# A change to a kernel

A Trainium2 kernel in raw Bass. Each change is traced through the code before it is run; then its result is given, and at the end why.

## The inputs

From the reference program:

~~~python
D_MODEL = 1024
BATCH = 1
SEQ = 1024
DEPTH = 1
CONV_WIDTH = D_MODEL // 2
RWKV_WIDTH = D_MODEL - CONV_WIDTH
RWKV_HEAD = 64
RWKV_HEADS = RWKV_WIDTH // RWKV_HEAD
CONV_K = 31
DECAY_LORA = 64
A_LORA = 64
GATE_LORA = 160
D_FF = 2816
FFN_CONV_K = 3
N_RWKV_IN = 3 * RWKV_WIDTH + DECAY_LORA + A_LORA + GATE_LORA
N_IN = 2 * CONV_WIDTH + N_RWKV_IN
RWKV_SPLITS = (RWKV_WIDTH, 2 * RWKV_WIDTH, 3 * RWKV_WIDTH,
               3 * RWKV_WIDTH + DECAY_LORA, 3 * RWKV_WIDTH + DECAY_LORA + A_LORA)
RMS_EPS = 1e-6
LN_EPS = 1e-5
LNX_EPS = 64e-5
DEPTH_2 = 2
HEAD_DIM = 64
ATTN_WIDTH = D_MODEL
N_Q_HEADS = ATTN_WIDTH // HEAD_DIM
N_KV_HEADS = N_Q_HEADS // 4
Q_PER_KV = N_Q_HEADS // N_KV_HEADS
KV_WIDTH = N_KV_HEADS * HEAD_DIM
WINDOW = 128
ATTN_BLOCK = 128
D_INNER = D_MODEL
SSM_HEAD_DIM = 64
N_SSM_HEADS = D_INNER // SSM_HEAD_DIM
N_SSM_GROUPS = 2
SSM_HEADS_PER_GROUP = N_SSM_HEADS // N_SSM_GROUPS
D_STATE = 128
CONV_WIDTH_2 = 4
CHUNK = 128
RMS_EPS_2 = 1e-5
def setup_inputs(seed=0):
    out = dict(first_inputs(seed))
    for name, value in second_inputs(seed + 1).items():
        if name != "x":
            out[name + "_2"] = value
    return out
def setup_inputs(seed=0):
    import zlib
    import numpy as np
    out = dict(_drawn_inputs(seed))
    spreads = {}
    factors = {'mix_post_g': 3.131,
     'conv_dw_b': 6.601,
     'conv_ln_g': 3.947,
     'conv_ln_b': 8.0,
     'w2': 4.409,
     'k_k': 4.347,
     'k_a': 3.777,
     'lnx_g': 5.781,
     'lnx_b': 8.0,
     'ffn_pre_g': 2.762,
     'ffn_post_g': 3.897,
     'ffn_dw_b': 6.919,
     'conv_b_2': 5.768,
     'd_skip_2': 2.752,
     'ssm_norm_w_2': 8.0,
     'sinks_2': 5.386}
    for name, (base, spread) in spreads.items():
        noise = np.random.default_rng([zlib.crc32(name.encode()), seed]).standard_normal(out[name].shape)
        drawn = base * np.exp(spread * noise) if base else spread * noise
        out[name] = __import__('jax').numpy.asarray(drawn.astype(out[name].dtype))
    for name, factor in factors.items():
        out[name] = (out[name] * factor).astype(out[name].dtype)
    return out
~~~

## The kernel

This version passes the check below. Parts that the changes do not touch are left out, as marked.

~~~python
from collections import namedtuple
from contextlib import ExitStack
import numpy as np
import concourse.bass as bass
from concourse import mybir
F32 = mybir.dt.float32
F32R = mybir.dt.float32r
ACT = mybir.ActivationFunctionType
ALU = mybir.AluOpType
AX = mybir.AxisListType.X
P = 128
T = 1024
D = 1024
TT = T // P
KT = D // P
# ... lines 16 to 20 left out
HD = 64
RH = CW // HD
LORA = 64
GLORA = 160
CH = 64
BLK = 16
D_FF = 2816
FT = D_FF // P
# ... lines 29 to 33 left out
DI = 1024
SH = DI // HD
SG = 2
# ... lines 37 to 39 left out
XT = XBC // P
# ... lines 41 to 85 left out
def alloc(m, ctx, name, shape, dtype=F32):
    m.tensors += 1
    return ctx.enter_context(m.nc.sbuf_tensor(f"{name}_sb{m.tensors}", shape, dtype))
# ... lines 89 to 94 left out
        self.ctx = ExitStack()
# ... lines 96 to 101 left out
    m.PS = m.ctx.enter_context(nc.psum_tensor("PS", [P, 8, 512], F32))
# ... lines 103 to 106 left out
    m.small = sb("small", [P, 64])
# ... lines 108 to 110 left out
    m.const = lambda name: m.consts[:, CONSTS[name][0]:CONSTS[name][0] + CONSTS[name][1]]
# ... lines 112 to 128 left out
class AdaRows:
    signals = "k_in0 k_in1 k_in2 k_in3 k_in4 k_in5 k_in6 k_in7 rows rows_out columns biased"
    def __init__(self, m, s, sub, slots, bank, row):
        self.m, self.s, self.sub, self.slots, self.bank, self.row = m, s, sub, slots, bank, row
        self.k_in = [s.k_in0, s.k_in1, s.k_in2, s.k_in3, s.k_in4, s.k_in5, s.k_in6, s.k_in7]
    def load(self, sp, k):
        at = 3 * D * self.sub
# ... lines 136 to 153 left out
    def finish(self, dve):
        m, s, i = self.m, self.s, self.sub
        dve.wait_ge(s.rows, 2)
        both = m.small[:, 32:32 + 2 * KT]
        turned = m.PS[:, self.bank, :].rearrange("p (c g a) -> p g c a", c=4, g=4)[:, :, :, 0]
# ... lines 159 to 168 left out
class NormedIn:
# ... lines 170 to 177 left out
        self.rstd, self.eps = m.small[:, TT:2 * TT], m.small[:, 2 * TT:2 * TT + 1]
        self.sums = m.small[:, 0:TT]
# ... lines 180 to 184 left out
    def sync(self, sp, first_weights=None):
# ... lines 186 to 198 left out
    def bank(self, n):
# ... lines 200 to 223 left out
    def scalar(self, act):
# ... lines 225 to 230 left out
        for k in range(TT):
# ... lines 232 to 236 left out
            nc.scalar.activation(self.rstd[:, k:k + 1], self.sums[:, k:k + 1], ACT.Sqrt, scale=1.0 / D,
                                 bias=self.eps).then_inc(s.rooted, 1)
# ... lines 239 to 241 left out
        for n in range(2 * KT):
            scale, shift = self.scale_shift(n)
# ... lines 244 to 246 left out
    def vector(self, dve):
# ... lines 248 to 257 left out
        for n in range(2 * KT):
            scale, shift = self.scale_shift(n)
# ... lines 260 to 276 left out
def half_product(m, pe, WH, WL, HH, HL, bank, half, ready=None):
# ... lines 278 to 284 left out
def in_projection(m, MIX, RKQ, V, LO, WA, G2, HH, HL, h):
    nc, t, PS = m.nc, m.t, m.PS
    with ExitStack() as ctx:
# ... lines 288 to 359 left out
        def _(act):
            h.scalar(act)
            act.wait_ge(s.om, 1)
            for n, (kind, i) in enumerate(jobs):
# ... lines 364 to 376 left out
                else:
                    r = rows((kind, i))
                    nc.scalar.activation(LO[0:r, i], bank2(m, pair(n), r), ACT.Identity,
                                         scale=om[0:r, 12 + i:13 + i]).then_inc(s.part, 1)
# ... lines 381 to 420 left out
def mixing_operands(m, MIX, RKQ, LO, WA, GM, G2, A, CS, PC, bonus, LB):
    nc, t, PS = m.nc, m.t, m.PS
    QW = 2 * P
    SLOTS = 3
    with ExitStack() as ctx:
# ... lines 426 to 442 left out
        eps = m.small[:, 0:1]
        both = m.small[:, 32:32 + 2 * KT]
# ... lines 445 to 472 left out
        def _(pe):
# ... lines 474 to 477 left out
            def spread(n, q, src, sem, count):
# ... lines 479 to 582 left out
        def _(act):
# ... lines 584 to 591 left out
            def exps(q):
# ... lines 593 to 647 left out
        def _(dve):
# ... lines 649 to 702 left out
            turned = PS[:, 5, :].rearrange("p (c g a) -> p g c a", c=4, g=4)[:, :, :, 0]
# ... lines 704 to 720 left out
def rwkv_recurrence(m, RKQ, V, A, PC, LO, G2, bonus, MIX, LB):
    nc, t, PS = m.nc, m.t, m.PS
    with ExitStack() as ctx:
# ... lines 724 to 731 left out
        S = alloc(m, ctx, "state", [P, 3, CT, HD])
        st = alloc(m, ctx, "stats", [P, 2, 4, RH])
# ... lines 734 to 779 left out
        count, filled, emptied, before, last_in, done = {"act": 0, "dve": 0}, {}, {}, {}, {}, 0
# ... lines 781 to 797 left out
        half = lambda c: slice(c * CH, (c + 1) * CH)
# ... lines 799 to 805 left out
        def _(pe):
# ... lines 807 to 814 left out
            for k, g, name, eng, banks in plan:
# ... lines 816 to 942 left out
                elif name == "YX":
                    pe.wait_ge(s.pe, filled[k, g, "S1"])
                    for f in range(CT):
                        for c in range(2):
                            last = pe.matmul(PS[half(c), b0, hcol(2 * f + 1 - c)], RKQ[feat(1 - c), f, chunk(c)],
                                             state(k, c)[feat(1 - c), f], start=False, stop=True,
                                             skip_group_check=True)
# ... lines 950 to 958 left out
        def _(act):
# ... lines 960 to 967 left out
            def turned(key, b0):
                act.wait_ge(s.pe, filled[key])
                nc.scalar.copy(MIX_Y[:, :, unit_cols(key[0])], PS[:, b0, :].rearrange("p (q c) -> p q c", q=CT)
                               ).then_inc(s.act, 1)
# ... lines 972 to 1015 left out
        def _(pool):
# ... lines 1017 to 1026 left out
            ident = m.const("ident_heads").unsqueeze(1).to_broadcast([P, RH, CH])
# ... lines 1028 to 1044 left out
        def _(dve):
# ... lines 1046 to 1069 left out
            for k, g, name, eng, banks in plan:
# ... lines 1071 to 1096 left out
                elif name == "MT":
                    ident = m.const("ident_heads").unsqueeze(1).unsqueeze(1).to_broadcast([P, 2, CT, HD])
# ... lines 1099 to 1117 left out
def out_projection(m, tiles, w, GM, X, dst):
    nc, t, PS = m.nc, m.t, m.PS
    with ExitStack() as ctx:
# ... lines 1121 to 1130 left out
        ss, rstd, eps = m.small[:, 0:TT], m.small[:, TT:2 * TT], m.small[:, 2 * TT:2 * TT + 1]
# ... lines 1132 to 1174 left out
        def _(act):
            def part(n):
# ... lines 1177 to 1179 left out
                if q >= CT and not g:
                    i = q - CT
                    nc.scalar.activation(tiles[q], tiles[q], ACT.Silu, scale=m.col("conv_ln_g", i),
                                         bias=m.col("conv_ln_b", i)).then_inc(s.gate, 1)
# ... lines 1184 to 1224 left out
def up_projection(m, MID, HH, HL, h):
    nc, t, PS = m.nc, m.t, m.PS
    with ExitStack() as ctx:
# ... lines 1228 to 1276 left out
        def _(act):
            h.scalar(act)
            with act.Fori(0, FT // 2) as i:
                for j in range(2):
                    act.wait_ge(s.mid, i * 2 + j + 1)
                    for c in range(2):
                        ch = i * 2 + (j + c * FT)
                        act.wait_ge(s.tile_done, i * 4 + 2 * j + c + 1 + 2)
                        nc.scalar.activation(Z[:, c], bank2(m, 2 * j + c), ACT.Identity,
                                             scale=col("ffn_w", i * 6 + (j + c * FT) * 3 + 2), bias=col("ffn_b", ch)
# ... lines 1287 to 1313 left out
def down_projection(m, MID, GM, src, dst, ahead):
    nc, t, PS = m.nc, m.t, m.PS
    SLOTS, LAST = 5, 4
    with ExitStack() as ctx:
# ... lines 1318 to 1328 left out
        ss, base, rstd, eps = (m.small[:, 2 * i * TT:2 * (i + 1) * TT] for i in range(4))
        eps = eps[:, 0:1]
# ... lines 1331 to 1347 left out
        def _(pool):
            for i in range(len(steps)):
# ... lines 1350 to 1354 left out
                nc.gpsimd.tensor_tensor(WL[:, i % SLOTS], RAW[:, i % 2], WH[:, i % SLOTS], ALU.subtract
                                        ).then_inc(s.split, 1)
        @block.tensor
        def _(pe):
# ... lines 1359 to 1364 left out
            for i in range(2 * FT - LAST):
                pe.wait_ge(s.split, i + 1)
                pe.wait_ge(s.low, i + 1)
                for k in range(TT):
                    if i == FT:
                        pe.wait_ge(s.moved, k + 1)
# ... lines 1371 to 1378 left out
            pe.wait_ge(s.split, 2 * FT)
# ... lines 1380 to 1385 left out
        def _(act):
            def high(i):
                if i >= SLOTS:
                    act.wait_ge(s.used, i - SLOTS + 1)
                nc.scalar.copy(MH[:, i % SLOTS], MID[:, steps[i][1]]).then_inc(s.high, 1)
            for i in range(FT):
                high(i)
            for k in range(TT):
                act.wait_ge(s.prod, k + 1)
                nc.scalar.copy(F[:, k], PS[:, k, :]).then_inc(s.moved, 1)
# ... lines 1396 to 1399 left out
            act.wait_ge(s.eps, 1)
            act.wait_ge(s.moved, TT)
            act.wait_ge(s.low, 2 * FT)
            junk = MID[:, TT, 0:NH]
            for k in range(TT):
                if k:
                    act.wait_ge(s.sq, k)
                nc.scalar.activation(junk, F[:, k], ACT.Square, accum_out=ss[:, k:k + 1]).then_inc(s.sq, 1)
            act.wait_ge(s.sq, TT)
            nc.scalar.activation(base[:, 0:TT], ss[:, 0:TT], ACT.Identity, scale=1.0 / D, bias=eps).then_inc(s.based, 1)
            act.wait_ge(s.based, 1)
            for k in range(TT):
# ... lines 1412 to 1416 left out
                nc.scalar.activation(rstd[:, k:k + 1], ss[:, TT + k:TT + k + 1], ACT.Sqrt, scale=1.0 / D,
                                     bias=base[:, k:k + 1]).then_inc(s.rooted, 1)
        @block.vector
        def _(dve):
            v = nc.vector
            v.memset(eps, RMS_EPS).then_inc(s.eps, 1)
            for i, (half, q) in enumerate(steps):
                dve.wait_ge(s.high, i + 1)
                v.tensor_tensor(ML[:, i % SLOTS], MID[:, q], MH[:, i % SLOTS], ALU.subtract).then_inc(s.low, 1)
            dve.wait_ge(s.x_in, 16)
            dve.wait_ge(s.moved, TT)
            dve.wait_ge(s.sq, TT)
            for k in range(TT):
                scaled = MID[:, TT + 1 + k % 2]
                dve.wait_ge(s.rooted, k + 1)
# ... lines 1432 to 1446 left out
class TurnedIn:
# ... lines 1448 to 1452 left out
    def tensor(self, pe, half):
        m, s = self.m, self.s
        for n in range(half * KT, half * KT + KT):
# ... lines 1456 to 1461 left out
            last.then_inc(s.turned, 1)
    def ready(self, pe, half, k):
        pe.wait_ge(self.s.low, half * KT + k + 1)
    def scalar(self, act):
        for n in range(2 * KT):
            act.wait_ge(self.s.turned, n + 1)
# ... lines 1468 to 1473 left out
class StepSizes:
# ... lines 1475 to 1480 left out
        self.sums, self.ends = m.PS[:, 0, 0:TT * SH], m.PS[:, 2, 0:TT * SH]
    def sync(self, sp):
        sp.dma_start(self.rows[:, 0], self.dt_bias.to_broadcast([P, SH])).then_inc(self.s.par_in, 16)
        sp.dma_start(self.rows[:, 1], self.a_log.to_broadcast([P, SH])).then_inc(self.s.par_in, 16)
    def scalar_raw(self, act):
# ... lines 1486 to 1491 left out
        nc.scalar.activation(self.tmp[:, 1], self.tmp[:, 0], ACT.Exp, scale=-1.0).then_inc(s.e, 1)
# ... lines 1493 to 1497 left out
    def scalar_ends(self, act):
# ... lines 1499 to 1503 left out
        act.wait_ge(s.turned, 1)
# ... lines 1505 to 1532 left out
    def tensor_sums(self, pe):
        pe.wait_ge(self.s.chain, 5 + 2 * 7 + 3)
        pe.matmul(self.sums, self.m.const("tri"), self.DA[:], start=True, stop=True).then_inc(self.s.sums, 1)
    def tensor_ends(self, pe):
        pe.wait_ge(self.s.acs, 1)
        pe.matmul(self.ends, self.m.const("minus_last"), self.NA[:], start=True, stop=True).then_inc(self.s.last, 1)
        pe.transpose(self.m.PS[:, 3, 0:TT * SH], self.NA[:], self.m.const("ident")).then_inc(self.s.turned, 1)
def projections_and_attention(m, layer, w, sinks, HH, HL, x, step, attn_d, xbc_d, gate_d, primed):
    nc, t, PS = m.nc, m.t, m.PS
    G4 = 4
    with ExitStack() as ctx:
        KH = alloc(m, ctx, "k", [P, 4, T])
        V = alloc(m, ctx, "v", [P, TT, KVW])
# ... lines 1546 to 1548 left out
        ST = alloc(m, ctx, "staged", [P, 2, T])
# ... lines 1550 to 1578 left out
        before = {job: sum(o[0] in ("xbc", "zs") for o in staged[:j] if slot[o] == slot[job])
# ... lines 1580 to 1589 left out
        def _(sp):
            step.sync(sp)
            sp.dma_start(SK[:], sinks.to_broadcast([P, QH])).then_inc(s.sink_in, 16)
            for n, (kind, i) in enumerate(jobs):
                if n >= 3:
                    sp.wait_ge(s.split, n - 2)
# ... lines 1596 to 1609 left out
        def _(pe):
            def half_tile(n, half):
                if half == 0:
                    pe.wait_ge(s.split, n + 1)
                    if n >= 2:
                        free(pe, n - 2)
                bank = 2 * pair(n) + half
# ... lines 1617 to 1640 left out
            def turn(u):
                g, nb = units[u]
                pe.wait_ge(s.probs, u + 1)
                for a in range(2):
                    if a == 0 and nb == 0:
                        pe.sem_inc(s.turned, 1)
# ... lines 1647 to 1651 left out
                    last.then_inc(s.turned, 1)
# ... lines 1653 to 1663 left out
            for n, job in enumerate(first):
# ... lines 1665 to 1668 left out
                if job[0] == "dt":
# ... lines 1670 to 1674 left out
                    last.then_inc(s.small, 1)
                if job == ("q", 0):
# ... lines 1677 to 1681 left out
                    last.then_inc(s.small, 1)
# ... lines 1683 to 1700 left out
        def _(pool):
            def split(n):
                raw = RAW[:, n % 3] if n else primed.raw
                if n:
                    pool.wait_ge(raw_in[n % 3], 16 * (n // 3 + (n % 3 > 0)))
                else:
                    pool.wait_ge(primed.ahead_in, 16)
                if n >= 2:
                    pool.wait_ge(s.tile, n - 1)
                nc.gpsimd.tensor_copy(WH[:, n % 2], raw).then_inc(s.wchain, 1)
                pool.wait_ge(s.wchain, n + 1)
                nc.gpsimd.tensor_tensor(WL[:, n % 2], raw, WH[:, n % 2], ALU.subtract).then_inc(s.split, 1)
# ... lines 1713 to 1723 left out
        def _(act):
# ... lines 1725 to 1732 left out
            def evacuate(n):
# ... lines 1734 to 1736 left out
                if kind in ("v", "dt", "xbc", "zs"):
                    st = ST[:, slot[kind, i]]
                    if before[kind, i]:
                        act.wait_ge(stage[slot[kind, i]], 16 * before[kind, i])
                    elif kind in ("dt", "xbc", "zs"):
                        act.wait_ge(s.small, 1 if kind == "dt" else 2)
# ... lines 1743 to 1754 left out
                elif kind in ("v", "dt"):
                    nc.scalar.copy(st, src).then_inc(s.act_free, 1)
                elif kind == "zs":
                    nc.scalar.activation(st, src, ACT.Silu).then_inc(s.act_free, 1)
                    act.wait_ge(s.act_free, act_jobs.index((kind, i)) + 1)
                    store((kind, i))
                else:
                    ch = layer * XT + i
                    nc.scalar.activation(st, src, ACT.Identity, bias=m.col("conv_b_2", ch),
                                         scale=m.col("conv_w_2", ch * CK2 + CK2 - 1)).then_inc(s.tap, 1)
# ... lines 1765 to 1772 left out
            def exps(u):
                g, nb = units[u]
                act.wait_ge(s.neg, u + 1)
                nc.scalar.activation(ES[:, u % 2], ES[:, u % 2], ACT.Exp).then_inc(s.exps, 1)
                for i in range(G4):
                    p = SC[:, u % 2, i, lo(nb):2 * P]
                    nc.scalar.activation(p, p, ACT.Exp, bias=NM[:, u % 2, i:i + 1],
                                         accum_out=DN[:, u % 2, i:i + 1]).then_inc(s.exps, 1)
            def move0(u):
# ... lines 1782 to 1784 left out
                act.wait_ge(s.turned, 2 * u + 1)
# ... lines 1786 to 1789 left out
            for n in range(F - 1):
                evacuate(n)
                if jobs[n] == ("dt", 0):
                    act.wait_ge(s.small, 1)
                    nc.scalar.copy(V[:], PS[:, 0:4, :].rearrange("p a b -> p (a b)").rearrange(
                        "p (l c) -> p l c", l=TT)).then_inc(s.small_free, 1)
                if jobs[n] == ("q", 0):
                    act.wait_ge(s.small, 2)
# ... lines 1798 to 1819 left out
        def _(dve):
            do = Chain(dve, s.chain)
            v = nc.vector
            def bias(u):
# ... lines 1824 to 1827 left out
                if u >= 2:
                    dve.wait_ge(s.turned, 2 * (u - 1))
# ... lines 1830 to 1839 left out
            def move1(u):
                dve.wait_ge(s.turned, 2 * u + 2)
# ... lines 1842 to 1844 left out
            def inverse(u):
                dve.wait_ge(s.exps, 5 * u + 5)
                do(v.tensor_tensor(DN[:, u % 2], DN[:, u % 2], ES[:, u % 2], ALU.add))
                v.reciprocal(RD[:, u % 2], DN[:, u % 2]).then_inc(s.rden, 1)
            def taps(n):
# ... lines 1850 to 1853 left out
                ch, st = layer * XT + i, ST[:, slot[kind, i]]
                for tap in range(1, CK2):
                    ins = v.scalar_tensor_tensor(out=st[:, tap:T], in0=bank2(m, pair(n))[:, 0:T - tap],
                                                 scalar=m.col("conv_w_2", ch * CK2 + CK2 - 1 - tap),
                                                 in1=st[:, tap:T], op0=ALU.mult, op1=ALU.add)
# ... lines 1859 to 1861 left out
            def gate(u):
# ... lines 1863 to 1873 left out
            for u in range(N + 1):
                if u < N:
                    bias(u)
# ... lines 1877 to 1880 left out
                if u:
                    taps(F + u - 1)
                    gate(u - 1)
def state_space_and_mix(m, layer, d_skip, xbc_d, gate_d, rows_d, attn_d, y_d, src, w, ln_g, ln_b, dst, ahead,
                        DT, A, NA, EI, DE, CD):
    nc, t, PS, X = m.nc, m.t, m.PS, m.HT
    GW = DI // SG
    SLOTS, WS = 3, 9
    UNITS, FREE = 4 * TT, 2 * TT + 2
    with ExitStack() as ctx:
        RS = alloc(m, ctx, "inverse_rms", [P, 2, HD])
        XB = alloc(m, ctx, "xbc", [P, 2, XT, P])
        ZS = alloc(m, ctx, "z_gate", [P, KT, P])
        YT = alloc(m, ctx, "y_turned", [P, 2, KT, P])
        E = alloc(m, ctx, "decays", [P, SLOTS, SH, P])
        XDT = alloc(m, ctx, "x_dt", [P, DI])
        XDE = alloc(m, ctx, "x_dt_decayed", [P, DI])
# ... lines 1898 to 1904 stand in the diff
        AL = alloc(m, ctx, "attn_low", [P, 2, KT, P], F32R)
        RAW = alloc(m, ctx, "w_raw", [P, 4, NH])
        WH = alloc(m, ctx, "w_high", [P, WS, NH], F32R)
        WL = alloc(m, ctx, "w_low", [P, WS, NH], F32R)
        Y, S = YS[:, 0:2], YS[:, 2:4]
        raw = YS[:].rearrange("p a (b n) -> p (a b) n", n=NH)
        LN, junk = E[:, 2].rearrange("p (a h) n -> p a (h n)", a=2), XDT[:]
        sums = m.small[:, 0:2 * TT].rearrange("p (a b) -> p a b", a=2)
# ... lines 1913 to 1919 stand in the diff
        x_in, aa_in, raw_in, y_out = [s.x_in0, s.x_in1, s.x_in2], [s.aa_in0, s.aa_in1], [s.raw0, s.raw1, s.raw2, s.raw3], [s.y_out0, s.y_out1]
        first_in = [s.first_in0, s.first_in1]
        block = ctx.enter_context(nc.Block())
# ... lines 1923 to 1932 stand in the diff
        def slot_empty(eng, i):
            j, q = (i - WS) // KT, (i - WS) % KT
            if q == KT - 1:
                eng.wait_ge(s.prod, TT * (j + 1))
            else:
                eng.wait_ge(s.piece, (KT - 1) * j + q + 1)
        heads = lambda pair: PS[:, pair, :].rearrange("p a (h c) -> p (a h) c", c=HD)
        tiles = lambda pair: PS[:, pair, :].rearrange("p a (b c) -> p (a b) c", b=4)
        chunk = lambda ap: ap.rearrange("k p t -> p k t")
        part = lambda h: slice(h % 2 * HD, (h % 2 + 1) * HD)
        turned = lambda h: PS[part(h), 2 + h // 8, h % 8 // 2 * P:(h % 8 // 2 + 1) * P]
        by_tile = lambda ap: ap.rearrange("p (k n) -> p k n", k=KT)
        @block.sync
        def _(sp):
            def rows(c):
                sp.dma_start(E[:, c % SLOTS], rows_d[c * SH:(c + 1) * SH].unsqueeze(0).to_broadcast([P, SH, P])
                             ).then_inc(row_in[c % SLOTS], 16)
            def rate_rows(c):
                if c >= 2:
                    sp.wait_ge(s.yo_out, c - 1)
                pairs = rows_d[c * SH:(c + 1) * SH].rearrange("(q a) t -> a q t", a=2)
                for a in range(2):
                    sp.dma_start(ER[part(a)], pairs[a:a + 1].to_broadcast([HD, KT, P])).then_inc(s.er_in, 16)
            def inputs(c):
                sp.dma_start(XB[:, c % 2], chunk(xbc_d[:, :, cols(c)])).then_inc(xb_in[c % 2], 16)
            def gates(c):
                if c:
                    sp.wait_ge(s.gate, c)
# ... lines 1961 to 1979 left out
            sp.dma_start(skip[:], d_skip.to_broadcast([P, SH])).then_inc(s.skip_in, 16)
# ... lines 1981 to 1992 left out
            residual(2)
            for c in range(TT):
                if c and c + 1 < TT:
                    rate_rows(c + 1)
                sp.wait_ge(s.yd, c + 1)
                if c + 3 < TT:
# ... lines 1999 to 2004 stand in the diff
                if c + 1 < TT:
                    gates(c + 1)
                for i in {0: range(KT + 4, WS + 4), 2: range(WS + 4, WS + KT + 4),
                          6: range(WS + KT + 4, WS + 2 * KT + 4)}.get(c, ()):
                    weights(i)
            store(TT - 1)
            sp.dma_start(LN[:, 0], ln_g.to_broadcast([P, D])).then_inc(s.ln_in, 16)
            sp.dma_start(LN[:, 1], ln_b.to_broadcast([P, D])).then_inc(s.ln_in, 16)
            if ahead:
                ahead.load(sp)
            for i in range(WS + 2 * KT + 4, 4 * KT):
# ... lines 2016 to 2021 left out
        def _(pe):
            pieces = [(u, q) for u in range(UNITS) for q in range(KT)]
            def fill(n):
                for _ in range(n):
                    u, q = pieces.pop(0)
                    k = u % TT
# ... lines 2028 to 2034 stand in the diff
                            pe.wait_ge(s.wfirst, i + 1)
                        else:
                            pe.wait_ge(s.wsplit, i - KT + 1)
                    for a, b in ((AH, WH), (AH, WL), (AL, WH)):
                        last = pe.matmul(PS[:, bank(u), :], a[:, u % 2, q], b[:, i % WS],
                                         start=q == 0 and a is AH and b is WH, stop=q == KT - 1 and a is AL)
# ... lines 2041 to 2044 left out
            def b_and_cb(c):
                pe.wait_ge(xb_in[c % 2], 16 * (c // 2 + 1))
                if c:
                    pe.wait_ge(s.moved, c)
                    pe.wait_ge(s.cb, c)
                for g in range(SG):
                    pe.transpose(PS[:, B_BANK, g * P:(g + 1) * P], XB[:, c % 2, KT + g], m.const("ident"))
                for g in range(SG):
                    last = pe.matmul(PS[:, B_BANK, (2 + g) * P:(3 + g) * P], XB[:, c % 2, KT + g],
                                     XB[:, c % 2, KT + SG + g], start=True, stop=True)
                last.then_inc(s.b, 1)
            def x_turned(c):
                if c:
                    pe.wait_ge(s.st_out, c)
                for q in range(KT):
                    last = pe.transpose(PS[:, q // 4, (q % 4) * P:(q % 4 + 1) * P], XB[:, c % 2, q], m.const("ident"))
                last.then_inc(s.x, 1)
            def from_state(c):
                pe.wait_ge(s.st_out, c)
                pe.wait_ge(s.y, c)
                for h in range(SH):
                    last = pe.matmul(turned(h), S[:, c % 2, h * HD:(h + 1) * HD], XB[:, c % 2, KT + SG + h // 8],
                                     start=True, stop=True)
                last.then_inc(s.yo, 1)
            def to_state(c):
                pe.wait_ge(s.moved, c + 1)
                pe.wait_ge(s.xde, c + 1)
                for g in range(SG):
                    last = pe.matmul(PS[:, g, :], BC[:, c % 2, g * P:(g + 1) * P], XDE[:, g * GW:(g + 1) * GW],
                                     start=True, stop=True)
                last.then_inc(s.st, 1)
            def within(c):
# ... lines 2077 to 2092 stand in the diff
                if c:
                    pe.wait_ge(s.normed, c)
                for q in range(KT // SG):
# ... lines 2096 to 2115 stand in the diff
            for c in range(TT):
                if c + 1 < TT:
                    b_and_cb(c + 1)
                fill(1)
                if c:
                    from_state(c)
                fill(2)
# ... lines 2123 to 2133 left out
                if c:
                    spread(c - 1)
                fill(6)
            pe.wait_ge(s.y, TT)
            pe.wait_ge(s.xde, TT)
# ... lines 2139 to 2141 left out
            spread(TT - 1)
            fill(len(pieces))
        @block.gpsimd
        def _(pool):
            def split(i):
                pool.wait_ge(raw_in[i % 4], 16 * (i // 4 - KT // 4 + 1))
                piece = RAW[:, i % 4]
                if i >= WS:
                    slot_empty(pool, i)
                nc.gpsimd.tensor_copy(WH[:, i % WS], piece).then_inc(s.wchain, 1)
                pool.wait_ge(s.wchain, i - KT + 1)
                nc.gpsimd.tensor_tensor(WL[:, i % WS], piece, WH[:, i % WS], ALU.subtract).then_inc(s.wsplit, 1)
            def grow(c):
                pool.wait_ge(s.st_out, c)
                if c >= 2:
# ... lines 2157 to 2171 stand in the diff
        def _(act):
            def load(u):
                if u < UNITS:
                    state, _, k = unit(u)
                    if state:
                        act.wait_ge(y_out[k % 2], 16 * (k // 2 + 1))
# ... lines 2178 to 2190 left out
            def norm(k):
# ... lines 2192 to 2194 left out
                nc.scalar.activation(junk, X[:, k], ACT.Square, bias=minus_mean[:, k:k + 1],
                                     accum_out=squares[:, k:k + 1]).then_inc(s.squared, 1)
                act.wait_ge(s.squared, TT + k + 1)
                nc.scalar.activation(rstd[:, k:k + 1], squares[:, k:k + 1], ACT.Sqrt, scale=1.0 / D, bias=ln_eps
                                     ).then_inc(s.root, 1)
            def move(c):
                act.wait_ge(s.b, c + 1)
                if c >= 2:
                    act.wait_ge(s.st, c - 1)
                nc.scalar.copy(BC[:, c % 2, 0:2 * P], PS[:, B_BANK, 0:2 * P]).then_inc(s.moved, 1)
            def rates(c):
                act.wait_ge(s.er_in, 32 * c)
                nc.scalar.activation(ER[:], ER[:], ACT.Exp, scale=-1.0).then_inc(s.rates, 1)
            def floors(c):
                e = E[:, c % SLOTS]
                act.wait_ge(row_in[c % SLOTS], 16 * (c // SLOTS + 1))
                for h in range(SH):
                    at = c * SH + h
                    nc.scalar.activation(e[:, h], e[:, h], ACT.Relu, bias=A[:, at:at + 1]).then_inc(s.floored, 1)
            def exps(c):
                e = E[:, c % SLOTS]
                act.wait_ge(s.floored, SH * (c + 1))
                nc.scalar.activation(e, e, ACT.Exp, scale=-1.0).then_inc(s.exps, 1)
            def square(c):
                act.wait_ge(s.gate, c + 1)
                if c:
                    act.wait_ge(s.ss, c)
                nc.scalar.activation(by_tile(Y[:, c % 2]), YT[:, c % 2], ACT.Square).then_inc(s.squared, 1)
# ... lines 2223 to 2230 stand in the diff
            high(0)
            for i in range(KT):
                first(i)
            high(1)
            act.wait_ge(s.kept, 1)
            floors(0)
            high(2)
            exps(0)
# ... lines 2239 to 2241 left out
            exps(1)
            for c in range(TT):
# ... lines 2244 to 2250 left out
                else:
                    high(a + 2)
                    rates(1)
# ... lines 2254 to 2257 left out
                if c and c + 1 < TT:
                    rates(c + 1)
                if c + 2 < TT:
                    exps(c + 2)
            square(TT - 1)
            high(FREE + 1)
            root(TT - 1)
            act.wait_ge(s.kept, 4)
            act.wait_ge(s.yd, TT)
            for u in range(FREE + 2, UNITS):
# ... lines 2268 to 2273 left out
        def _(dve):
# ... lines 2275 to 2278 left out
            def add(u):
                state, half, k = unit(u)
                if u < TT and k in RESIDUAL:
                    dve.wait_ge(x_in[RESIDUAL.index(k)], 16)
                dve.wait_ge(s.prod, u + 1)
                x = X[:, k, half * NH:(half + 1) * NH]
                if state:
                    v.scalar_tensor_tensor(out=x, in0=x, scalar=1.0, in1=PS[:, bank(u), :], op0=ALU.mult, op1=ALU.add,
                                           accum_out=sums[:, half, k:k + 1]).then_inc(s.added, 1)
                else:
                    v.scalar_tensor_tensor(out=x, in0=x, scalar=ALPHA, in1=PS[:, bank(u), :], op0=ALU.mult, op1=ALU.add
                                           ).then_inc(s.added, 1)
# ... lines 2291 to 2308 left out
            def masked(c):
                dve.wait_ge(s.moved, c + 1)
                if c >= 2:
                    dve.wait_ge(s.masked, 2 * c - 2)
                v.tensor_tensor(BC[:, c % 2, 2 * P:4 * P].rearrange("p (g n) -> p g n", g=SG),
                                PS[:, B_BANK, 2 * P:4 * P].rearrange("p (g n) -> p g n", g=SG),
                                m.const("tri").unsqueeze(1).to_broadcast([P, SG, P]), ALU.mult).then_inc(s.cb, 1)
            def weigh(c):
                dve.wait_ge(s.exps, c + 1)
                dve.wait_ge(s.cb, c + 1)
                for g in range(SG):
                    e = E[:, c % SLOTS, 8 * g:8 * g + 8]
                    cb = BC[:, c % 2, (2 + g) * P:(3 + g) * P].unsqueeze(1).to_broadcast([P, SH // SG, P])
                    v.tensor_tensor(e, e, cb, ALU.mult).then_inc(s.masked, 1)
            def inputs(c):
                dve.wait_ge(s.x, c + 1)
                if c:
                    dve.wait_ge(s.yd, c)
                    dve.wait_ge(s.st, c)
                v.tensor_tensor(by_head(XDT[:]), heads(X_ST), wide(DT, c), ALU.mult).then_inc(s.xdt, 1)
                v.tensor_tensor(by_head(XDE[:]), heads(X_ST), wide(DE, c), ALU.mult).then_inc(s.xde, 1)
            def gate(c):
                dve.wait_ge(s.y, c + 1)
                dve.wait_ge(s.z_in, 16 * (c + 1))
                if c >= 2:
                    dve.wait_ge(y_out[c % 2], 16 * (c // 2))
                v.tensor_tensor(YT[:, c % 2], by_tile(Y[:, c % 2]), ZS[:], ALU.mult).then_inc(s.gate, 1)
            def invert(c):
# ... lines 2337 to 2347 stand in the diff
            v.tensor_tensor(DE[:], DE[:], DT[:], ALU.mult).then_inc(s.kept, 1)
            v.memset(ln_eps, LN_EPS).then_inc(s.kept, 1)
            v.memset(sums, 0.0).then_inc(s.kept, 1)
            dve.wait_ge(s.kept, 2)
            masked(0)
            low(0)
            for i in range(KT):
                first(i)
            low(1)
            inputs(0)
            add(0)
# ... lines 2359 to 2367 stand in the diff
            for c in range(TT):
                y = Y[:, c % 2]
                a = 2 * c + 2
                if c:
                    add(a - 1)
                low(a + 1)
# ... lines 2374 to 2382 stand in the diff
                    if c:
                        dve.wait_ge(s.grown, c)
                        v.tensor_tensor(after, after, PS[:, X_ST, :].rearrange("p a b -> p (a b)"), ALU.add
                                        ).then_inc(s.st_out, 1)
                    else:
                        dve.wait_ge(s.wfirst, KT)
                        v.tensor_copy(after, PS[:, X_ST, :].rearrange("p a b -> p (a b)")).then_inc(s.st_out, 1)
                if c + 1 < TT:
                    masked(c + 1)
                if c and c + 1 < TT:
# ... lines 2393 to 2407 stand in the diff
                else:
                    weigh(1)
                gate(c)
            add(FREE - 1)
            low(FREE + 1)
            add(FREE)
            invert(TT - 1)
            low(FREE + 2)
            add(FREE + 1)
            normalise(TT - 1)
            for u in range(FREE + 2, UNITS):
# ... lines 2419 to 2427 left out
def first_block(m, gate, x_mid, dst, ahead):
    nc, t = m.nc, m.t
    with ExitStack() as whole:
        GM = [gate, on_the_right(m, whole, "gate", [P, D])[:]]
        with ExitStack() as mixing:
            MIX = alloc(m, mixing, "mix", [P, CT, T])
            V = alloc(m, mixing, "values", [P, CT, T])
# ... lines 2435 to 2456 left out
            tiles = [V[:, q] for q in range(CT)] + [MIX[:, q] for q in range(CT)]
            out_projection(m, tiles, t.w_out, GM[0], alloc(m, mixing, "x_tokens", [P, TT, D]), x_mid)
# ... lines 2459 to 2465 left out
def second_layer(m, i, src, dst, primed, after):
    t = m.t
    row = lambda ap: ap[i:i + 1]
    scratch = lambda name, tiles: m.nc.dram_tensor(f"{name}_{i}", (tiles, P, T), F32, kind="Internal").ap()
# ... lines 2470 to 2544 left out
~~~

## The check

Each version is built for the chip and then run in the instruction-level simulator with its race detector on. The run must end, and the outputs must be finite and agree with the reference within bounds. A version can fail by a data race, a semaphore race, a deadlock, NaN or inf, wrong values, a read of memory that it has not written, or a refusal by the build. The simulator fills memory that was never written with NaN and refuses most reads of bytes that still belong to an earlier tile.

## Change 1, to the kernel above

~~~diff
--- before.py
+++ after.py
@@ -1898,7 +1898,8 @@
         YS = alloc(m, ctx, "y_and_state", [P, 4, DI])
         ER = alloc(m, ctx, "rates", [P, KT, P])
         BC = alloc(m, ctx, "b_and_cb", [P, 2, 512])
-        SKIP = alloc(m, ctx, "skip_diagonal", [P, KT, P])
+        FS = alloc(m, ctx, "from_state", [P, KT, P])
+        skip_col = alloc(m, ctx, "skip_columns", [P, KT])
         skip = alloc(m, ctx, "skip_rows", [P, SH])
         AA = alloc(m, ctx, "attn_raw", [P, 2, KT, P])
         AH = alloc(m, ctx, "attn_high", [P, 2, KT, P], F32R)
@@ -1913,7 +1914,7 @@
         minus_mean, rstd, squares = (m.small[:, i * TT:(i + 1) * TT] for i in range(2, 5))
         eps, ln_eps = m.small[:, 40:41], m.small[:, 41:42]
         s = phase(m, "skip_in row_in0 row_in1 row_in2 xb_in0 xb_in1 z_in x_in0 x_in1 x_in2 aa_in0 aa_in1 raw0 raw1 raw2 raw3 "
-                     "b x yo st yd ss spread er_in rates kept cb moved small xdt xde yo_out st_out y gate grown floored exps masked "
+                     "b x yo st yd ss spread er_in rates kept cb moved small skipped joined xdt xde yo_out st_out y gate grown floored exps masked "
                      "squared rooted inverse normed y_out0 y_out1 high low prod added "
                      "first_in0 first_in1 wfirst whigh wchain wsplit piece ln_in centre root chain out stored")
         row_in, xb_in = [s.row_in0, s.row_in1, s.row_in2], [s.xb_in0, s.xb_in1]
@@ -1923,10 +1924,10 @@
         by_head = lambda ap: ap.rearrange("p (h c) -> p h c", h=SH)
         wide = lambda ap, c: ap[:, c * SH:(c + 1) * SH].unsqueeze(2).to_broadcast([P, SH, HD])
         cols = lambda c: slice(c * P, (c + 1) * P)
-        X_ST, YO_YD, B_BANK, OUT = slice(0, 2), slice(2, 4), 4, 5
-        bank = lambda u: OUT if u < FREE else (u - FREE) % 4
+        X_ST, YO_YD, B_BANK, NORM = slice(0, 2), slice(2, 4), 4, 6
+        bank = lambda u: 5 + 2 * (u % 2) if u < FREE else (u - FREE) % 4
         RESIDUAL = [0, 1, 4, TT]
-        before = lambda u: u if u < FREE else u - 3
+        before = lambda u: u - 1 if u < FREE else u - 3
         def unit(u):
             part, k = u // TT, u % TT
             return part // 2, part % 2, k
@@ -1999,6 +2000,7 @@
                     rows(c + 3)
                 if c + 2 < TT:
                     sp.wait_ge(s.x, c + 1)
+                    sp.wait_ge(s.skipped, c + 1)
                     inputs(c + 2)
                 if c:
                     store(c - 1)
@@ -2028,7 +2030,7 @@
                     i = u // TT * KT + q
                     if q == 0:
                         pe.wait_ge(s.low, u + 1)
-                        if u and before(u):
+                        if before(u) > 0:
                             pe.wait_ge(s.added, before(u))
                     if k == 0:
                         if i < KT:
@@ -2077,16 +2079,10 @@
                 pe.wait_ge(s.xdt, c + 1)
                 if c:
                     pe.wait_ge(s.yo_out, c)
-                else:
-                    pe.wait_ge(s.small, 2)
-                for q in range(KT):
-                    pe.matmul(PS[:, 2 + q // 4, (q % 4) * P:(q % 4 + 1) * P], SKIP[:, q], XB[:, c % 2, q],
-                              start=q % 4 == 0, stop=False, skip_group_check=True)
                 for h in range(SH):
                     if h % 8 == 0:
                         pe.wait_ge(s.masked, 2 * c + h // 8 + 1)
-                    last = pe.matmul(turned(h), XDT[:, h * HD:(h + 1) * HD], E[:, c % SLOTS, h], start=False, stop=True,
-                                     skip_group_check=True)
+                    last = pe.matmul(turned(h), XDT[:, h * HD:(h + 1) * HD], E[:, c % SLOTS, h], start=True, stop=True)
                 last.then_inc(s.yd, 1)
             def square_sums(c):
                 pe.wait_ge(s.squared, c + 1)
@@ -2096,20 +2092,17 @@
                     for r in range(4):
                         g, a = r // 2, r % 2
                         at = (g * (KT // SG) + q) * P + a * HD
-                        last = pe.matmul(PS[32 * r:32 * r + 32, 6, 0:HD], m.const("ones")[:, 0:32],
+                        last = pe.matmul(PS[32 * r:32 * r + 32, NORM, 0:HD], m.const("ones")[:, 0:32],
                                          Y[:, c % 2, at:at + HD], start=q == 0,
                                          stop=q == KT // SG - 1)
                 last.then_inc(s.ss, 1)
             def spread(c):
                 pe.wait_ge(s.inverse, c + 1)
-                for a in range(2):
-                    for g in range(SG):
-                        r = slice(32 * (2 * g + a), 32 * (2 * g + a) + 32)
-                        last = pe.matmul(PS[:, 6 + g, a * HD:(a + 1) * HD], m.const("headpick")[r, 0:P], RS[r, c % 2],
-                                         start=True, stop=True)
-                    last.then_inc(s.spread, 1)
-                    if a == 0:
-                        pe.wait_ge(s.spread, 2 * c + 1)
+                for r in range(4):
+                    last = pe.matmul(PS[:, NORM, P + r * HD:P + (r + 1) * HD],
+                                     m.const("ident")[:, 32 * r:32 * r + 1].to_broadcast([P, P]), RS[:, c % 2],
+                                     start=True, stop=True)
+                last.then_inc(s.spread, 1)
             b_and_cb(0)
             x_turned(0)
             fill(2 * KT)
@@ -2157,15 +2150,26 @@
                     pool.wait_ge(s.yo, c - 1)
                 nc.gpsimd.tensor_tensor(by_head(S[:, (c + 1) % 2]), by_head(S[:, c % 2]), wide(CD, c), ALU.mult
                                         ).then_inc(s.grown, 1)
+            def skip_term(c):
+                pool.wait_ge(xb_in[c % 2], 16 * (c // 2 + 1))
+                if c >= 2:
+                    pool.wait_ge(s.ss, c - 1)
+                nc.gpsimd.tensor_tensor(by_tile(Y[:, c % 2]), XB[:, c % 2, 0:KT],
+                                        skip_col[:].unsqueeze(2).to_broadcast([P, KT, P]), ALU.mult).then_inc(s.skipped, 1)
             pool.wait_ge(s.wfirst, KT)
+            pool.wait_ge(s.small, 2)
+            skip_term(0)
             for i in range(KT, WS):
                 split(i)
-            for c in range(1, 4):
+            skip_term(1)
+            for c in range(1, TT - 1):
                 grow(c)
-            for i in range(WS, WS + KT):
-                split(i)
-            for c in range(4, TT - 1):
-                grow(c)
+                if c > 1:
+                    skip_term(c)
+                if c == 3:
+                    for i in range(WS, WS + KT):
+                        split(i)
+            skip_term(TT - 1)
             for i in range(WS + KT, 4 * KT):
                 split(i)
         @block.scalar
@@ -2223,8 +2227,8 @@
             def root(c):
                 act.wait_ge(s.ss, c + 1)
                 if c >= 2:
-                    act.wait_ge(s.spread, 2 * c - 2)
-                nc.scalar.activation(RS[:, c % 2], PS[:, 6, 0:HD], ACT.Sqrt, scale=1.0 / GW, bias=eps).then_inc(s.rooted, 1)
+                    act.wait_ge(s.spread, c - 1)
+                nc.scalar.activation(RS[:, c % 2], PS[:, NORM, 0:HD], ACT.Sqrt, scale=1.0 / GW, bias=eps).then_inc(s.rooted, 1)
             load(0)
             load(1)
             move(0)
@@ -2337,11 +2341,11 @@
                 dve.wait_ge(s.rooted, c + 1)
                 v.reciprocal(RS[:, c % 2], RS[:, c % 2]).then_inc(s.inverse, 1)
             def normalise(c):
-                dve.wait_ge(s.spread, 2 * c + 2)
+                dve.wait_ge(s.spread, c + 1)
                 for q in range(KT):
                     h = YT[:, c % 2, q]
                     ins = v.scalar_tensor_tensor(out=h, in0=h, scalar=m.col("norm_w_2", layer * KT + q),
-                                                 in1=PS[:, 6 + q // (KT // SG), 0:P], op0=ALU.mult, op1=ALU.mult)
+                                                 in1=PS[:, NORM, (1 + q // (KT // SG)) * P:(2 + q // (KT // SG)) * P], op0=ALU.mult, op1=ALU.mult)
                 ins.then_inc(s.normed, 1)
             v.memset(eps, RMS_EPS_2)
             v.tensor_scalar(A[:], NA[:], -1.0, None, ALU.mult).then_inc(s.kept, 1)
@@ -2359,9 +2363,7 @@
             dve.wait_ge(s.skip_in, 16)
             for a in range(2):
                 half = slice(a * HD, (a + 1) * HD)
-                v.tensor_tensor(SKIP[half], m.const("ident")[half].unsqueeze(1).to_broadcast([HD, KT, P]),
-                                skip[half].rearrange("p (q a) -> p a q", a=2)[:, a].unsqueeze(2).to_broadcast([HD, KT, P]),
-                                ALU.mult).then_inc(s.small, 1)
+                v.tensor_copy(skip_col[half], skip[half].rearrange("p (q a) -> p a q", a=2)[:, a]).then_inc(s.small, 1)
             low(2)
             add(1)
             weigh(0)
@@ -2374,9 +2376,7 @@
                 if c:
                     dve.wait_ge(s.yo, c)
                     dve.wait_ge(s.rates, c)
-                    if c >= 2:
-                        dve.wait_ge(s.ss, c - 1)
-                    v.tensor_tensor(by_tile(y), tiles(YO_YD), ER[:], ALU.mult).then_inc(s.yo_out, 1)
+                    v.tensor_tensor(FS[:], tiles(YO_YD), ER[:], ALU.mult).then_inc(s.yo_out, 1)
                 if c < TT - 1:
                     dve.wait_ge(s.st, c + 1)
                     after = S[:, (c + 1) % 2]
@@ -2393,15 +2393,16 @@
                     weigh(c + 1)
                 if c:
                     invert(c - 1)
-                dve.wait_ge(s.yd, c + 1)
+                dve.wait_ge(s.skipped, c + 1)
                 if c:
                     dve.wait_ge(s.yo_out, c)
-                    v.tensor_tensor(by_tile(y), by_tile(y), tiles(YO_YD), ALU.add).then_inc(s.y, 1)
-                else:
-                    v.tensor_copy(by_tile(y), tiles(YO_YD)).then_inc(s.y, 1)
+                    v.tensor_tensor(by_tile(y), by_tile(y), FS[:], ALU.add).then_inc(s.joined, 1)
+                    dve.wait_ge(s.joined, c)
+                dve.wait_ge(s.yd, c + 1)
+                v.tensor_tensor(by_tile(y), by_tile(y), tiles(YO_YD), ALU.add).then_inc(s.y, 1)
+                add(a)
                 if c + 1 < TT:
                     inputs(c + 1)
-                add(a)
                 low(a + 2)
                 if c:
                     normalise(c - 1)
~~~

### Trace

1. The hunks in order.
 - Allocation: `SKIP` goes, `FS` [P,8,128] and `skip_col` [P,8] come.
 - Semaphores `skipped` and `joined` are added.
 - `bank(u)` gives 5 or 7 below FREE, `before` becomes u-1, and `NORM` is bank 6.
 - sp waits `skipped` before reloading XB.
 - The `before(u) > 0` guard changes.
 - `within` drops the SKIP matmuls and uses `start=True`.
 - `square_sums` uses `NORM`; `spread` becomes four full-K matmuls with one increment.
 - Pool gains `skip_term` and a merged grow/split order.
 - `root` and `normalise` get new counts, and `normalise` new columns.
 - DVE fills `skip_col`, writes `FS`, joins Y in two adds, and runs `add(a)` before `inputs(c+1)`.

2. Space. `SKIP` was 8·128·4 = 4096 B per partition. `FS` is 4096 B and `skip_col` 32 B. The growth is 32 B plus any padding, so no total is needed.

3. Output banks. Units 0,1,2,3 use banks 5,7,5,7. Unit 2 waits `added` ≥ 1, so unit 0 has been read; unit 17 waits 16, so unit 15 has been read. Units 0 and 1 have `before` of -1 and 0 and skip the wait, on fresh banks. Unit 18 (FREE) uses bank 0 after `s.y` TT and `s.xde` TT. Unit 22 reuses bank 0 and waits 19, which covers unit 18. Bank 7 was formerly `spread`'s second bank, and `spread` now writes only bank 6. DVE reads one of 5/7 while PE fills the other, so no two engines share the bank.

4. Does the shorter wait break X's read-modify-write? `add(u)` touches the same half as `add(u-16)`. PE waited for adds up to u-2 before unit u, and DVE waits `prod` u+1, so the older add is complete.

5. `spread` values. `ident[:, 32r]` broadcast to [P,P] is a stationary operand whose row 32r is ones and all else zero, so out[m,n] = RS[32r,n]. The target column is 128+64r. With r = 2g+a that equals (1+g)·128 + 64a, and `normalise` reads (1+q//4)·128 for group g = q//4. `square_sums` put group r//2, token half r%2 in quadrant r. `root` writes all 128 partitions of RS from four written quadrants, so no unwritten NaN multiplies a zero.

6. Bank 6 order. Each `start=True` clears bits, not data, as the Trainium skill's PSUM page states, so `spread`'s four disjoint column ranges survive one another. `root(c)` reads after `ss`; `spread(c)` waits `inverse`, which follows `rooted`; `normalise(c)` waits `spread` c+1; `square_sums(c+1)` waits `normed` c+1. The bank is a strict chain. The old wait between the a=0 and a=1 matmuls separated different row tiles writing one bank; every matmul is now full K, so its removal exposes nothing.

7. Spread counts. `root(2)` overwrites RS slot 0, read by `spread(0)`: it waits 1. `root(7)` waits 6, meaning `spread(5)`. Both match one increment per chunk.

8. `within`. Each head is one matmul to its own 64 partitions × 128 columns, in the form `from_state` uses. `start=True` overwrites, and nothing else accumulates there. The old YO contents were read by the `FS` op, which `yo_out` ≥ c covers. Chunk 0 has no earlier reader in this phase, and the removed `small` wait guarded only SKIP.

9. Skip values. `skip_col[half a, q] = skip[2q+a]`, and XB tile q holds heads 2q and 2q+1 on its partition halves, so the product equals the old diagonal matmul. Both copies increment `small`, and pool waits 2. Operands are SBUF only, which GpSimd may read; the PSUM reads stay on DVE and ACT.

10. Is YS still raw weights when `skip_term(0)` writes Y? Pool first waits `wfirst` ≥ KT. The code uses that same condition on DVE before the first state write into YS. Lines of `first` are left out, but that shown wait names all eight pieces.

11. Y reuse. `skip_term(2)` waits `ss` ≥ 1, hence `square_sums(0)`, hence `square(0)` and `gate(0)`. `skip_term(7)` waits 6. The dropped DVE wait on `ss` c-1 is therefore reached through `skipped` c+1 before the join. At c=1, `joined` becomes 1 and the wait is 1, so the second add reads finished data. `FS` is read only after `yo_out`; its next write follows the `joined` wait. ER is reloaded after `yo_out`, which still marks ER's reader.

12. XB reuse. sp at c waits `yd` c+1, `x` c+1 and `skipped` c+1 before `inputs(c+2)`. PE's `from_state(c)` precedes `within(c)`, so all readers are covered. Pool's wait on `xb_in` 16·(c//2+1) cannot be met by a later DMA, since that DMA needs `skipped` c+1 first.

13. Pool order and deadlock. The order is skip 0, split 8, skip 1, grow 1, grow 2, skip 2, grow 3, skip 3, splits 9–16, grow 4, skip 4 … grow 6, skip 6, skip 7, splits 17–31. Unit 8 runs in PE trip 3 and needs splits 8–15. Those need `skip_term(3)`: XB 3, issued by sp at c=1, and `ss` ≥ 2. DVE's `invert(c-1)` in trip c, with `spread(c-1)` in PE trip c, places `square_sums(1)` by trip 2. Split 16 needs `prod` 8, unit 7, in trip 2. sp at c=2 may stall in `weights`, but `inputs(4)`, `store(1)` and `gates(3)` are already issued.

14. Late trip. Unit 16 runs in trip 7 and needs splits up to 23, after `skip_term(7)`: XB 7 from sp c=5 and `ss` ≥ 6, from PE trip 6. Split 24 waits `prod` 16, unit 15, also trip 6. sp at c=6 issues `gates(7)` and `store(5)` before `weights`. No cycle appears.

15. Moved `add(a)`. It waits `prod` 2c+3. Can PE need something DVE does later in trip c? Unit a+1 now waits `added` a, supplied by `add(a-1)`, and `low(a+1)`, both at the start of the trip. `spread(c-1)` needs `invert(c-1)`, already earlier. `xdt`/`xde` for c+1 are named only by `within(c+1)` and `to_state(c+1)`. Lines 2123–2133 are left out; the printed waits give no backward edge. `low(a+2)` still follows `add(a)`, so AL is not overwritten early.

16. Forecast. The riskiest new access is pool writing Y ahead of time into memory shared with raw weights and with `square_sums`; `wfirst` ≥ KT and `s.ss` ≥ c-1 close it. What remains is the left-out PE order and the zero-step stationary operand, on whose legality the Trainium skill does not say. The printed lines point to a pass.

Verdict before the run: it passes the check (chance of passing: 85 in 100).

### Result

The version passed the check. It also gave the right result on a Trainium2 chip.

## Why change 1 passed

A near version failed with a data race:

~~~text
PsumBankConflict: PSUM bank conflict (core 0): PE WRITE(PS) and the earlier PE WRITE(PS) both use PSUM bank 6, partitions 0-31, and nothing orders them: the earlier instruction is PE instruction #11286 and engine PE is only synchronized with PE instructions through #11246. PSUM collision: two Tensor Engine matmuls from different row tiles (stationary operands at SBUF partitions 0 and 64, tiling mode 32x128) write the same PSUM bank quadrant (partitions 0-127 and 0-127) without ordering. The PE array runs different row tiles of one tiling mode concurrently; on trn2 this is NRT error 1004 (PSUM_COLLISION) at 4 or more fp32 columns per matmul and silently wrong sums at 1-2 columns.
[cut]
~~~

From that version to this one:

~~~diff
--- before.py
+++ after.py
@@ -2099,12 +2099,9 @@
             def spread(c):
                 pe.wait_ge(s.inverse, c + 1)
-                for a in range(2):
-                    for g in range(SG):
-                        r = slice(32 * (2 * g + a), 32 * (2 * g + a) + 32)
-                        last = pe.matmul(PS[:, NORM, (1 + g) * P + a * HD:(1 + g) * P + (a + 1) * HD], m.const("headpick")[r, 0:P], RS[r, c % 2],
-                                         start=True, stop=True)
-                    last.then_inc(s.spread, 1)
-                    if a == 0:
-                        pe.wait_ge(s.spread, 2 * c + 1)
+                for r in range(4):
+                    last = pe.matmul(PS[:, NORM, P + r * HD:P + (r + 1) * HD],
+                                     m.const("ident")[:, 32 * r:32 * r + 1].to_broadcast([P, P]), RS[:, c % 2],
+                                     start=True, stop=True)
+                last.then_inc(s.spread, 1)
             b_and_cb(0)
             x_turned(0)
@@ -2231,5 +2228,5 @@
                 act.wait_ge(s.ss, c + 1)
                 if c >= 2:
-                    act.wait_ge(s.spread, 2 * c - 2)
+                    act.wait_ge(s.spread, c - 1)
                 nc.scalar.activation(RS[:, c % 2], PS[:, NORM, 0:HD], ACT.Sqrt, scale=1.0 / GW, bias=eps).then_inc(s.rooted, 1)
             load(0)
@@ -2345,5 +2342,5 @@
                 v.reciprocal(RS[:, c % 2], RS[:, c % 2]).then_inc(s.inverse, 1)
             def normalise(c):
-                dve.wait_ge(s.spread, 2 * c + 2)
+                dve.wait_ge(s.spread, c + 1)
                 for q in range(KT):
                     h = YT[:, c % 2, q]
~~~

The easiest place to break is packing the norm spread into one bank. `square_sums`, `root`, `spread` and `normalise` all now use `NORM`, bank 6. The near version kept the two row slices of each `a` trip: `r = slice(32 * (2 * g + a), ...)` gives partitions 0 and 64 for a = 0, and 32 and 96 for a = 1. Its only wait among the four matmuls stood between the trips, so the g = 0 and g = 1 matmuls ran as different row tiles into one bank. The message names stationary operands at partitions 0 and 64 and bank 6. In the kernel before the change, `PS[:, 6 + g, ...]` kept that pair in banks 6 and 7.

This version issues `m.const("ident")[:, 32 * r:32 * r + 1].to_broadcast([P, P])` against `RS[:, c % 2]`. Each matmul contracts all 128 partitions, so there are no separate row tiles. The selected row still gives RS[32r, n] on every output partition. The four writes take separate 64-column ranges from column 128. The TensorE page says matmuls start and complete in program order, so one increment on the last is enough. The rule on row tiles comes from the message, and the PSUM page agrees. Reuse of the bank is ordered by `s.rooted`, `s.inverse`, `s.spread` and `s.normed`.

The trace in hindsight. Step 6 decided it: different row tiles in one bank were the danger, and "every matmul is now full K" removes it. Step 5 recounts correctly: out = RS[32r, n], columns 128 + 64r.

Step 15 has two false phrases. `xdt`/`xde` "are named only by `within(c+1)` and `to_state(c+1)`": PE also has `pe.wait_ge(s.xde, TT)` after its loop, met by `inputs(7)` in DVE trip 6. "both at the start of the trip" fails for c = 0, where `add(1)` comes before the loop. Step 4's "adds up to u-2" holds only below FREE: from unit 18 on, `before(u)` is u-3, which gives adds up to u-4, still past u-16. In step 13, "Those need `skip_term(3)`" is true of splits 9 to 15 but not of split 8, which Pool issues before `skip_term(1)`. None of these alters the outcome.

Steps 10, 13, 14 and 15 leaned on left-out lines for `first`, sp or PE order. The pass settles the doubt in step 16 about the zero-step stationary operand: it was built, simulated and right on the chip.

To carry over. When matmuls that used separate PSUM banks are moved into one bank, check the start partition and height of each stationary operand and the output partitions: different row tiles of one tiling mode that write the same bank quadrant need ordering between them, while full 128-partition operands do not form separate row tiles.
